# A change to a kernel

A Trainium2 kernel in raw Bass. Each change is traced through the code before it is run; then its result is given, and at the end why.

## The inputs

From the reference program:

~~~python
D_MODEL = 1024
BATCH = 1
SEQ = 512
DEPTH = 2
N_MEM = 256
N_EVEN = (DEPTH + 1) // 2
N_ODD = DEPTH // 2
ALPHA = (2.0 * DEPTH) ** 0.25
BETA = (8.0 * DEPTH) ** -0.25
LN_EPS = 1e-5
NEG = -1e30
POOL_WIDTH = D_MODEL // 2
POOL_WINDOWS = (2, 4, 8, 16)
POOL_GROUP = POOL_WIDTH // len(POOL_WINDOWS)
NSA_HEADS = 8
NSA_KV_HEADS = 2
NSA_HEAD_DIM = (D_MODEL // 2) // NSA_HEADS
NSA_GROUP = NSA_HEADS // NSA_KV_HEADS
CMP_BLOCK = 32
CMP_STRIDE = 16
SEL_BLOCK = 64
SEL_COUNT = 16
WINDOW = 512
Q_BLOCK = 128
N_BRANCH = 3
FORCE_SCORE = 1e4
ROPE_THETA = 500000.0
ROT_DIM = NSA_HEAD_DIM // 4
Q_WIDTH = NSA_HEADS * NSA_HEAD_DIM
KV_WIDTH = NSA_KV_HEADS * NSA_HEAD_DIM
GATE_WIDTH = NSA_HEADS * N_BRANCH
EVEN_SPLITS = (POOL_WIDTH, Q_WIDTH, GATE_WIDTH) + (KV_WIDTH,) * (2 * N_BRANCH)
EVEN_IN_WIDTH = sum(EVEN_SPLITS)
RNN_WIDTH = 1280
RNN_BLOCKS = 10
RNN_BLOCK_W = RNN_WIDTH // RNN_BLOCKS
CONV_WIDTH = 4
LRU_C = 8.0
X_HEADS = 4
X_HEAD_DIM = D_MODEL // X_HEADS
~~~

The reference program's inputs, by name, type and shape:

~~~text
x: float32 [1, 512, 1024]
mem: float32 [1, 256, 1024]
positions: int32 [1, 512]
e_w_in: float32 [1, 1024, 1816]
e_pool_w: float32 [1, 4, 128, 128]
e_pool_scale: float32 [1, 512]
e_cmp_pos_k: float32 [1, 32, 64]
e_cmp_pos_v: float32 [1, 32, 64]
e_cmp_wk: float32 [1, 2048, 64]
e_cmp_wv: float32 [1, 2048, 64]
e_w_out: float32 [1, 1024, 1024]
o_w_in: float32 [1, 1024, 2560]
o_conv_w: float32 [1, 4, 1280]
o_conv_b: float32 [1, 1280]
o_wa: float32 [1, 10, 128, 128]
o_ba: float32 [1, 1280]
o_wx: float32 [1, 10, 128, 128]
o_bx: float32 [1, 1280]
o_lambda: float32 [1, 1280]
o_w_out: float32 [1, 1280, 1024]
x_wq: float32 [2, 1024, 1024]
x_wkv: float32 [2, 1024, 2048]
x_wo: float32 [2, 1024, 1024]
f_w_up: float32 [2, 1024, 5632]
f_w_down: float32 [2, 2816, 1024]
ln_g: float32 [2, 3, 1024]
ln_b: float32 [2, 3, 1024]
~~~

## The kernel

This version passes the check below. Parts that the changes do not touch are left out, as marked.

~~~python
from contextlib import ExitStack
import numpy as np
import concourse.bass as bass
from concourse import mybir
F32 = mybir.dt.float32
F32R = mybir.dt.float32r
BF16 = mybir.dt.bfloat16
I32 = mybir.dt.int32
ALU = mybir.AluOpType
ACT = mybir.ActivationFunctionType
AX = mybir.AxisListType
P = 128
D = 1024
KT = D // P
SEQ = 512
TT = SEQ // P
MEM = 256
MT = MEM // P
DEPTH = 2
ALPHA = (2.0 * DEPTH) ** 0.25
EPS = 1e-5
NEG = -1e30
WINDOWS = (2, 4, 8, 16)
HEADS, KV_HEADS, HD = 8, 2, 64
# ... lines 25 to 38 left out
BANK = 512
RING = 4
C_ID = 0
# ... lines 42 to 44 left out
C_CMASK = C_INVF + HALF
C_ROWOK = C_CMASK + TT * 32
C_END = C_ROWOK + TT
V_POSK, V_POSV = 0, CMP_BLOCK
V_PSCALE = 2 * CMP_BLOCK
V_CONVW = V_PSCALE + 4
V_CONVB = V_CONVW + CONV * RT
V_BA = V_CONVB + RT
V_BX = V_BA + RT
# ... lines 54 to 59 left out
def shape_constants():
# ... lines 61 to 67 left out
    for t in range(TT):
        ends = np.arange(32) * CMP_STRIDE + CMP_BLOCK - 1
        tok = t * P + np.arange(P)
        c[:, C_CMASK + t * 32:C_CMASK + (t + 1) * 32] = np.where(ends[None, :] <= tok[:, None], 0.0, NEG)
        c[:, C_ROWOK + t] = tok >= CMP_BLOCK - 1
# ... lines 73 to 83 stand in the diff
            g += [("oin0", KT, 4, 0), ("oin1", KT, 4, 0), ("ra0", 0, 4, 0), ("ia0", 0, 4, 0)]
            g += [("oin2", KT, 4, 0), ("ra1", 0, 4, 0), ("ia1", 0, 4, 0)]
            g += [("oin3", KT, 4, 0), ("ra2", 0, 2, 0), ("ia2", 0, 2, 0), ("oin4", KT, 4, 0)]
            g += [("oout0", RT, 0, 4), ("oout1", RT, 0, 4)]
        g += [(f"ln{l}0_0", 0, 4, 4), (f"ln{l}0_1", 0, 4, 4)]
        g += [(f"q{l}_0", KT, 4, 0), (f"q{l}_1", KT, 4, 0), (f"xattn{l}", 0, 0, 0)]
        g += [(f"xo{l}_0", 0, 4, 4), (f"xo{l}_1", 0, 4, 4)]
# ... lines 91 to 100 left out
PLAN = plan_groups()
INDEX = {name: i for i, (name, _, _, _) in enumerate(PLAN)}
CHUNK0 = {name: sum(k for _, k, _, _ in PLAN[:i]) for name, i in INDEX.items()}
ACT_BEFORE = {name: sum(a for _, _, a, _ in PLAN[:i]) for name, i in INDEX.items()}
DVE_BEFORE = {name: sum(v for _, _, _, v in PLAN[:i]) for name, i in INDEX.items()}
ACT_AFTER = {name: ACT_BEFORE[name] + PLAN[i][2] for name, i in INDEX.items()}
DVE_AFTER = {name: DVE_BEFORE[name] + PLAN[i][3] for name, i in INDEX.items()}
# ... lines 108 to 116 left out
    qb, b, _, heads = UNITS[u]
    return [(kb, r) for kb in range(1 if b == "cmp" else qb + 1) for r in range(heads)]
PT_BEFORE = [sum((len(unit_blocks(v)) + 3) // 4 for v in range(u)) for u in range(len(UNITS) + 1)]
def hybrid_trunk(nc, a, out):
    ctx = ExitStack()
    with ctx:
# ... lines 123 to 130 left out
        x_res, _ = place("x_res", [P, TT, D], F32)
        fm_hi, _ = place("fm_hi", [P, KT, SEQ], F32R)
        fm_lo, _ = place("fm_lo", [P, KT, SEQ], F32R)
        w_raw, _ = place("w_raw", [P, RING, COLS], F32)
        w_hi, _ = place("w_hi", [P, RING, COLS], F32R)
        w_lo, _ = place("w_lo", [P, RING, COLS], F32R)
        k_mem, _ = place("k_mem", [P, KT, MEM], F32)
        v_mem, o_v = place("v_mem", [P, MT, D], F32)
        consts, _ = place("consts", [P, C_END], F32)
        chan, _ = place("chan", [P, V_END], F32)
        ident_b, _ = place("ident_b", [P, P], BF16)
        causal_b, _ = place("causal_b", [P, P], BF16)
        cmask_b, _ = place("cmask_b", [P, TT, 32], BF16)
        stats, _ = place("stats", [P, TT, 2, 6], F32)
        mv, _ = place("mv", [P, TT, 2], F32)
        lnc, _ = place("lnc", [P, 4, TT], F32)
        negmax, _ = place("negmax", [P, 2, HEADS], F32)
        rowsum, _ = place("rowsum", [P, 2, HEADS], F32)
        weight, _ = place("weight", [P, 2, HEADS], F32)
        gates, _ = place("gates", [P, TT, GATES], F32)
        kcT, _ = place("kcT", [P, KV_HEADS, NCMP], F32)
        vc_tok, _ = place("vc_tok", [NCMP, KV_HEADS * HD], F32)
        trig, _ = place("trig", [P, 2, TT + 1, HALF], F32)
        lru_c, _ = place("lru_c", [P, 2, RT], F32)
        ln_g, o_ln = place("ln_g", [P, D], F32)
        ln_b, _ = place("ln_b", [P, D], F32)
        cur[0] = o_ln + 10 * 2 * P * 4
        m0 = cur[0]
        mem_hi, _ = place("mem_hi", [P, KT, MEM], F32R)
        mem_lo, _ = place("mem_lo", [P, KT, MEM], F32R)
        G = cur[0]
# ... lines 162 to 183 left out
        mem_tok = at("mem_tok", [P, MT, D], F32, G)
# ... lines 185 to 196 left out
        R = m0
# ... lines 198 to 200 left out
        tm = at("tm", [P, 4, SEQ], F32, R + 16512 + 2 * 8192)
# ... lines 202 to 209 left out
        ps = ctx.enter_context(nc.psum_tensor("ps", [P, 8, BANK], F32))
        def sem(name):
            return ctx.enter_context(nc.semaphore(name))
        w_landed = [sem(f"w_landed{i}") for i in range(RING)]
        s_x = [sem(f"s_x{t}") for t in range(TT)]
        s_consts, s_mem, s_rows, s_pos = sem("s_consts"), sem("s_mem"), sem("s_rows"), sem("s_pos")
        s_cmpw, s_poolw, s_lnp, s_wgates, s_posb = sem("s_cmpw"), sem("s_poolw"), sem("s_lnp"), sem("s_wgates"), sem("s_posb")
        s_out = sem("s_out")
        w_rounded, w_split, w_used = sem("w_rounded"), sem("w_split"), sem("w_used")
        filled = sem("filled")
        evac_a, evac_d = sem("evac_a"), sem("evac_d")
        a_chain, d_chain = sem("a_chain"), sem("d_chain")
        tables_ready, cols_ready = sem("tables_ready"), sem("cols_ready")
        ang_ready, trig_ready = sem("ang_ready"), sem("trig_ready")
        pooled_ready, q_ready, kdup_ready, rawpos_ready = sem("pooled_ready"), sem("q_ready"), sem("kdup_ready"), sem("rawpos_ready")
        kcdup_ready = sem("kcdup_ready")
        scored, maxed, exped = sem("scored"), sem("maxed"), sem("exped")
        turned, pt_d, summed, pv_done, o_evac, o_ready = sem("turned"), sem("pt_d"), sem("summed"), sem("pv_done"), sem("o_evac"), sem("o_ready")
# ... lines 228 to 233 stand in the diff
        sp_ready, sp_exp, lru_ready, pads_ready, keep_ready = sem("sp_ready"), sem("sp_exp"), sem("lru_ready"), sem("pads_ready"), sem("keep_ready")
        block = ctx.enter_context(nc.Block())
        ident = consts[:, C_ID:C_ID + P]
        def chunk_sources():
            def rows(w, k, cols, n):
                return [(w[k * P:(k + 1) * P, cols:cols + n], 0, n)]
            for name, steps, _, _ in PLAN:
# ... lines 241 to 270 left out
        LANDS = [0] * RING
        LANDED = []
        for c, pieces in enumerate(CHUNKS):
            LANDS[c % RING] += 16 * len(pieces)
            LANDED.append(LANDS[c % RING])
# ... lines 276 to 282 stand in the diff
            sp.dma_start(consts[:, :], a["consts"]).then_inc(s_consts, 16)
            for t in range(TT):
                sp.dma_start(x_res[:, t, :], a["x"][0, t * P:(t + 1) * P, :]).then_inc(s_x[t], 16)
            sp.dma_start(pos_i[:, 0:TT], a["positions"][0].rearrange("(t p) -> p t", p=P),
                         allow_slow_non_contiguous=True).then_inc(s_pos, 16)
            sp.dma_start(pos_i[0:NCMP, TT:TT + 1],
                         a["positions"][0, CMP_BLOCK - 1:SEQ].rearrange("(n o) -> n o", o=1)[::CMP_STRIDE, :],
                         allow_slow_non_contiguous=True).then_inc(s_pos, 16)
            sp.dma_start(rows_posk[:, 0, :], a["e_cmp_pos_k"][0]).then_inc(s_rows, 16)
            sp.dma_start(rows_posk[:, 1, :], a["e_cmp_pos_k"][0]).then_inc(s_rows, 16)
            sp.dma_start(rows_posv[:, 0, :], a["e_cmp_pos_v"][0]).then_inc(s_rows, 16)
            sp.dma_start(rows_posv[:, 1, :], a["e_cmp_pos_v"][0]).then_inc(s_rows, 16)
            sp.dma_start(rows_ps[:, :], a["e_pool_scale"][0].rearrange("(g p) -> g p", p=P)).then_inc(s_rows, 16)
# ... lines 296 to 301 left out
            def weights(first, last):
                for c in range(first, last):
                    if c >= RING:
                        sp.wait_ge(w_split, c - RING + 1)
                    for src, o, n in CHUNKS[c]:
                        sp.dma_start(w_raw[:, c % RING, o:o + n], src).then_inc(w_landed[c % RING], 16)
# ... lines 308 to 314 stand in the diff
                                 a[name][0].rearrange("(l d) e -> d l e", d=HD)).then_inc(s_cmpw, 16)
# ... lines 316 to 331 stand in the diff
            weights(CHUNK0["oin1"], CHUNK0["oout0"])
# ... lines 333 to 346 stand in the diff
        def _(pool):
            for c in range(len(CHUNKS)):
                s, n = c % RING, WIDTH[c]
# ... lines 350 to 352 left out
        def group_filled(eng, name):
            if PLAN[INDEX[name]][1]:
                eng.wait_ge(w_used, CHUNK0[name] + PLAN[INDEX[name]][1])
            else:
                eng.wait_ge(filled, TURNED[name])
# ... lines 358 to 360 left out
        def bank(name, j):
            return ps[:, 4 * (INDEX[name] % 2) + j, :]
        def fm_target(tile_hi, name, j):
            t, k = 2 * int(name[-1] if name != "tm" else 0) + j // 2, 4 * (j % 2)
            return tile_hi[:, k:k + 4, t * P:(t + 1) * P]
        def quarter(p):
            return p.rearrange("p (k s) -> p k s", s=P)
        @block.tensor
        def _(pe):
            def begin(name):
                i = INDEX[name]
                if i >= 2:
                    before = PLAN[i - 2][0]
                    evacuated(before)
                return 4 * (i % 2)
            def evacuated(name):
                if ACT_AFTER[name]:
                    pe.wait_ge(evac_a, ACT_AFTER[name])
                if DVE_AFTER[name]:
                    pe.wait_ge(evac_d, DVE_AFTER[name])
# ... lines 381 to 388 left out
            def turn_tokens(name, tok, tiles):
                b0 = begin(name)
                for i, t in enumerate(tiles):
                    for k in range(KT):
                        last = turn(ps[:, b0 + 2 * i + k // 4, (k % 4) * P:(k % 4 + 1) * P], tok[:, t, k * P:(k + 1) * P])
                last.then_inc(filled, 1)
            fm = (fm_hi, fm_lo)
            mem = (mem_hi, mem_lo)
            def product(name, act, tokens, feature_major, col0=(0, P, 2 * P, 3 * P), ready=None, order=None):
                b0, steps = begin(name), PLAN[INDEX[name]][1]
                hi, lo = act
# ... lines 400 to 421 left out
            turn_tokens("x1", x_res, (2, 3))
            b0 = begin("small")
            pe.wait_ge(s_rows, 16 * (5 + CONV + 4))
            turn(ps[:, b0, V_POSK:V_POSK + CMP_BLOCK], rows_posk[:, :, :].rearrange("l a d -> l (a d)"), CMP_BLOCK)
            turn(ps[:, b0, V_POSV:V_POSV + CMP_BLOCK], rows_posv[:, :, :].rearrange("l a d -> l (a d)"), CMP_BLOCK)
            turn(ps[:, b0, V_PSCALE:V_PSCALE + 4], rows_ps[:, :], 4)
# ... lines 428 to 433 stand in the diff
            b0 = begin("mix")
            pe.wait_ge(s_poolw, 16)
            pe.wait_ge(pooled_ready, 4)
            for g in range(4):
                last = nc.tensor.matmul(ps[:, b0 + g, :], pool_w[:, g, :], pool_in[:, g, PAD:], start=True, stop=True)
            last.then_inc(filled, 1)
            b0 = begin("tq")
# ... lines 441 to 445 left out
            b0 = begin("tk")
# ... lines 447 to 453 left out
            b0 = begin("cmp")
# ... lines 455 to 466 left out
            b0 = begin("tkc")
# ... lines 468 to 473 left out
            def scores(u):
                qb, b, h0, heads = UNITS[u]
                b0 = 2 * (u % 2)
# ... lines 477 to 481 left out
                for hh in range(h0, h0 + heads):
                    half = slice((hh % 2) * HD, (hh % 2 + 1) * HD)
                    q, g, bank_ = qT[half, hh // 2, qb * P:(qb + 1) * P], hh // GROUP, b0 + hh % 2
                    if b == "cmp":
                        c0 = (hh // 2) * 32
                        last = nc.tensor.matmul(ps[:, bank_, c0:c0 + NCMP], q, kcT[half, g, :], start=False, stop=True,
                                                skip_group_check=True)
                    else:
                        n = (qb + 1) * P
                        nc.tensor.matmul(ps[:, bank_, :n], q, kT[half, BRANCHES.index(b), g, :n], start=True, stop=False,
                                         skip_group_check=True)
# ... lines 493 to 495 left out
            def turn_probs(u):
# ... lines 497 to 500 left out
                for j in range(0, len(blocks), 4):
# ... lines 502 to 504 left out
                    for jj, (kb, r) in enumerate(blocks[j:j + 4]):
                        p = probs_of(u, r)[:, kb * P:kb * P + n]
                        last = nc.tensor.matmul(ps[0:n, 4 + i % 2, jj * P:(jj + 1) * P], p, ident, start=True, stop=True,
                                                is_transpose=True if n == P else None)
# ... lines 509 to 535 left out
            b0 = 4 * (INDEX["to"] % 2)
            for t in range(TT):
                for k in range(4):
                    last = turn(ps[:, b0 + t, k * P:(k + 1) * P], o_tok[:, t, k * P:(k + 1) * P])
# ... lines 540 to 548 stand in the diff
            product("v0_1", mem, MEM, False)
            for l in range(DEPTH):
                if l:
                    def recurrence_gates(n):
# ... lines 553 to 555 left out
                        for i, kind in enumerate(("ra", "ia")):
                            b0 = begin(f"{kind}{n}")
# ... lines 558 to 566 left out
                    product("oin3", fm, SEQ, True)
                    recurrence_gates(2)
                    product("oin4", fm, SEQ, True)
                    for n in (0, 1):
# ... lines 571 to 579 stand in the diff
                product(f"q{l}_1", fm, SEQ, True)
                evacuated(f"q{l}_1")
                def x_scores(u):
                    v = l * TT + u
# ... lines 584 to 606 left out
                for n in (0, 1):
                    b0 = 4 * (INDEX[f"xo{l}_{n}"] % 2)
# ... lines 609 to 623 left out
                product(f"dn{l}_0", (g_hi, g_lo), SEQ, False, ready=lambda k: pe.wait_ge(g_ready, l * FT + k + 1))
# ... lines 625 to 630 left out
        def _(act):
            chain = [0]
            def settle(ins):
                chain[0] += 1
                ins.then_inc(a_chain, 1)
                act.wait_ge(a_chain, chain[0])
            rounded = [0]
            def round_weights(last):
                for c in range(rounded[0], min(last, len(CHUNKS))):
                    s, n = c % RING, WIDTH[c]
                    act.wait_ge(w_landed[s], LANDED[c])
                    if c >= RING:
                        act.wait_ge(w_used, c - RING + 1)
                    nc.scalar.activation(w_hi[:, s, :n], w_raw[:, s, :n], ACT.Copy).then_inc(w_rounded, 1)
                rounded[0] = max(rounded[0], last)
            def round_on(n, name, step=None):
                limit = CHUNK0[name] + (PLAN[INDEX[name]][1] if step is None else step) + RING - 1
                round_weights(min(rounded[0] + n, limit))
            def filled_by(name):
                round_weights(CHUNK0[name] + PLAN[INDEX[name]][1] + RING - 1)
                group_filled(act, name)
# ... lines 652 to 658 stand in the diff
            nc.scalar.activation(chan[:, :], bank("small", 0)[:, 0:V_END], ACT.Copy).then_inc(evac_a, 1)
            act.wait_ge(ang_ready, 1)
            nc.scalar.activation(trig[:, 1, :, :].rearrange("p t f -> p (t f)"), ang[:, 0, :], ACT.Sin).then_inc(trig_ready, 1)
            nc.scalar.activation(trig[:, 0, :, :].rearrange("p t f -> p (t f)"), ang[:, 1, :], ACT.Sin).then_inc(trig_ready, 1)
            act.wait_ge(sp_ready, 1)
            nc.scalar.activation(lru_c[:, 1, :], lru_c[:, 0, :], ACT.Exp).then_inc(sp_exp, 1)
            act.wait_ge(pads_ready, 1)
# ... lines 666 to 671 stand in the diff
            filled_by("ein2")
            for j in range(4):
                nc.scalar.activation(kv_tok[:, j, :], bank("ein2", j), ACT.Copy).then_inc(evac_a, 1)
            filled_by("ein3")
            nc.scalar.activation(gateT[:, :], bank("ein3", 0)[0:GATES, :], ACT.Sigmoid).then_inc(evac_a, 1)
            for n in (0, 1):
                nc.scalar.activation(raw_cmp[:, n, :], bank("ein3", 1 + n), ACT.Copy).then_inc(evac_a, 1)
            filled_by("mix")
            for j in range(4):
                nc.scalar.activation(fm_hi[:, j, :], bank("mix", j), ACT.Copy,
                                     scale=chan[:, V_PSCALE + j:V_PSCALE + j + 1]).then_inc(evac_a, 1)
            filled_by("tq")
            for j in range(4):
                nc.scalar.activation(qT[:, j, :], bank("tq", j), ACT.Copy).then_inc(evac_a, 1)
            filled_by("tk")
            for j in range(4):
                nc.scalar.activation(kT[:, j // 2, j % 2, :], bank("tk", j), ACT.Copy).then_inc(evac_a, 1)
            filled_by("cmp")
            b0 = 4 * (INDEX["cmp"] % 2)
            cmp_banks = ps[0:NCMP, b0:b0 + 2, :]
            nc.scalar.activation(kc_tok[:, :, :], cmp_banks[:, :, 0:HD], ACT.Copy).then_inc(evac_a, 1)
            nc.scalar.activation(vc_tok[:, :].rearrange("n (g d) -> n g d", d=HD), cmp_banks[:, :, HD:2 * HD], ACT.Copy).then_inc(evac_a, 1)
            nc.scalar.activation(gates[:, :, :].rearrange("p t c -> p (t c)"), bank("cmp", 2)[:, 0:TT * GATES], ACT.Copy).then_inc(evac_a, 1)
            filled_by("tkc")
            for g in range(KV_HEADS):
                nc.scalar.activation(kcT[:, g, :], bank("tkc", g)[:, 0:NCMP], ACT.Copy).then_inc(evac_a, 1)
            def exps(u):
                qb, b, h0, heads = UNITS[u]
                act.wait_ge(maxed, u + 1)
                for r in range(heads):
                    hh = h0 + r
                    n, c0 = (NCMP, (hh // 2) * 32) if b == "cmp" else ((qb + 1) * P, 0)
                    last = nc.scalar.activation(probs_of(u, r)[:, :n], ps[:, 2 * (u % 2) + hh % 2, c0:c0 + n], ACT.Exp,
                                                bias=negmax[:, u % 2, r:r + 1], accum_out=rowsum[:, u % 2, r:r + 1])
                last.then_inc(exped, 1)
            for u in range(len(UNITS)):
                if u >= 2:
                    act.wait_ge(summed, u - 1)
                exps(u)
# ... lines 711 to 717 stand in the diff
                    for j in range(4):
                        nc.scalar.activation(k_mem[:, 4 * n + j, :], bank(f"k{l}_{n}", j)[:, :MEM], ACT.Copy).then_inc(evac_a, 1)
            def values_evac(l):
                for n in (0, 1):
                    filled_by(f"v{l}_{n}")
                    for m in range(MT):
                        nc.scalar.activation(v_mem[:, m, 512 * n:512 * (n + 1)], bank(f"v{l}_{n}", m), ACT.Copy).then_inc(evac_a, 1)
            def norm(l, i, spread):
                v = 3 * l + i
# ... lines 727 to 746 stand in the diff
                    def gate_evac(n, meanwhile):
                        first, tiles, name = GATE_SETS[n]
                        if name != "oin2":
                            filled_by(name)
                        for j in range(tiles):
                            i = gates_done[0]
                            nc.scalar.activation(gg[:, :], bank(name, j), ACT.Gelu_apprx_tanh).then_inc(evac_a, 1)
                            act.wait_ge(gg_used, i + 1)
                            nc.scalar.activation(y_hi[:, first + j, :], h[:, first + j, :], ACT.Copy).then_inc(y_hi_ready, 1)
# ... lines 756 to 760 left out
                    def x_evac(n):
# ... lines 762 to 766 left out
                        for j in range(tiles):
                            nc.scalar.activation(x_pad[:, n % 2, j, CONV - 1:], bank(name, b + j), ACT.Copy).then_inc(evac_a, 1)
                    def lru(n, meanwhile):
# ... lines 770 to 774 left out
                        for j in range(tiles):
                            nc.scalar.activation(ra[:, j, :], bank(f"ra{n}", j), ACT.Sigmoid,
                                                 bias=chan[:, V_BA + first + j:V_BA + first + j + 1]).then_inc(evac_a, 1)
                        round_on(1, meanwhile)
                        group_filled(act, f"ia{n}")
                        for j in range(tiles):
                            nc.scalar.activation(ib[:, j, :], bank(f"ia{n}", j), ACT.Sigmoid,
                                                 bias=chan[:, V_BX + first + j:V_BX + first + j + 1]).then_inc(evac_a, 1)
# ... lines 783 to 789 left out
                        for j in range(tiles):
                            nc.scalar.activation(ra[:, j, :], ra[:, j, :], ACT.Exp,
                                                 scale=lru_c[:, 1, first + j:first + j + 1]).then_inc(ta_ready, 1)
                        for j in range(tiles):
                            round_on(1 + (j == 0), meanwhile)
                            act.wait_ge(m2_ready, done + j + 1)
                            nc.scalar.activation(tm[:, j, :], tm[:, j, :], ACT.Sqrt).then_inc(mult_ready, 1)
# ... lines 797 to 815 left out
                def x_exps(u):
# ... lines 817 to 820 left out
                    for r in range(X_HEADS):
                        c0 = (r % 2) * MEM
                        last = nc.scalar.activation(px[:, u % 2, r, :], ps[:, 2 * (u % 2) + r // 2, c0:c0 + MEM], ACT.Exp,
                                                    bias=negmax[:, u % 2, r:r + 1], accum_out=rowsum[:, u % 2, r:r + 1])
# ... lines 825 to 855 left out
        def _(dve):
            chain = [0]
            def settle(ins):
                chain[0] += 1
                ins.then_inc(d_chain, 1)
                dve.wait_ge(d_chain, chain[0])
            def low_part(lo, full, hi, done):
                nc.vector.tensor_tensor(lo, full, hi.bitcast(F32), ALU.subtract).then_inc(done, 1)
            def turn_evac(name, hi, lo):
                for j in range(4):
                    dve.wait_ge(evac_a, ACT_BEFORE[name] + j + 1)
                    low_part(fm_target(lo, name, j), quarter(bank(name, j)), fm_target(hi, name, j), evac_d)
            dve.wait_ge(s_consts, 16)
            nc.vector.tensor_copy(ident_b[:, :], consts[:, C_ID:C_ID + P]).then_inc(tables_ready, 1)
            nc.vector.tensor_copy(causal_b[:, :], consts[:, C_CAUSAL:C_CAUSAL + P]).then_inc(tables_ready, 1)
            nc.vector.tensor_copy(cmask_b[:, :, :].rearrange("p t n -> p (t n)"),
                                  consts[:, C_CMASK:C_CMASK + TT * 32]).then_inc(tables_ready, 1)
# ... lines 873 to 894 left out
            nc.vector.tensor_scalar(ang[:, 1, :], ang[:, 1, :], -1.0, np.pi / 2, ALU.mult, ALU.add).then_inc(ang_ready, 1)
# ... lines 896 to 908 left out
            settle(nc.vector.tensor_scalar(acc, w2, 1.0 / 17, 1.0 / 15, ALU.mult, ALU.add))
            for n in (13, 11, 9, 7, 5, 3, 1):
                settle(nc.vector.tensor_tensor(acc, acc, w2, ALU.mult))
                settle(nc.vector.tensor_scalar(acc, acc, 1.0 / n, None, ALU.add))
            settle(nc.vector.scalar_tensor_tensor(out=acc, in0=acc, scalar=2.0, in1=w, op0=ALU.mult, op1=ALU.mult))
            settle(nc.vector.tensor_scalar(z, lam, -1.0, 0.0, ALU.mult, ALU.max))
            settle(nc.vector.tensor_tensor(acc, acc, z, ALU.add))
# ... lines 916 to 921 stand in the diff
                while sh < win:
                    dst = pool_sum[:, n % 2, :]
                    settle(nc.vector.tensor_tensor(dst[:, PAD:], src[:, PAD:], src[:, PAD - sh:PAD + SEQ - sh], ALU.add))
                    src, sh, n = dst, 2 * sh, n + 1
                u = pool_in[:, g, :]
                settle(nc.vector.tensor_tensor(src[:, PAD:2 * PAD], src[:, PAD:2 * PAD],
                                               consts[:, C_PINV + g * PAD:C_PINV + (g + 1) * PAD], ALU.mult))
                settle(nc.vector.tensor_tensor(u[:, PAD:2 * PAD], src[:, PAD:2 * PAD], u[:, PAD:2 * PAD], ALU.subtract))
                nc.vector.scalar_tensor_tensor(out=u[:, 2 * PAD:], in0=src[:, 2 * PAD:], scalar=1.0 / win, in1=u[:, 2 * PAD:],
                                               op0=ALU.mult, op1=ALU.subtract).then_inc(pooled_ready, 1)
                dve.wait_ge(pooled_ready, g + 1)
            def rotate(x1, x2, cos, sin, tmp, done=None):
# ... lines 934 to 939 left out
                last = nc.vector.tensor_tensor(x2, x2, t0, ALU.add)
# ... lines 941 to 945 left out
            dve.wait_ge(evac_a, ACT_AFTER["ein1"])
# ... lines 947 to 951 left out
            dve.wait_ge(evac_a, ACT_AFTER["ein2"])
# ... lines 953 to 963 left out
            for n in (0, 1):
                dve.wait_ge(evac_a, ACT_BEFORE["ein3"] + 2 + n)
                for part in (0, 1):
                    c0 = (V_POSK, V_POSV)[n] + part * CMP_STRIDE
                    nc.vector.tensor_tensor(raw_pos[:, n, part, :].rearrange("p (b l) -> p b l", l=CMP_STRIDE),
                                            raw_cmp[:, n, :].rearrange("p (b l) -> p b l", l=CMP_STRIDE),
                                            chan[:, c0:c0 + CMP_STRIDE].unsqueeze(1).to_broadcast([P, SEQ // CMP_STRIDE, CMP_STRIDE]),
                                            ALU.add).then_inc(rawpos_ready, 1)
            for j in range(4):
                dve.wait_ge(evac_a, ACT_BEFORE["mix"] + j + 1)
                nc.vector.scalar_tensor_tensor(out=fm_lo[:, j, :], in0=bank("mix", j), scalar=chan[:, V_PSCALE + j:V_PSCALE + j + 1],
                                               in1=fm_hi[:, j, :].bitcast(F32), op0=ALU.mult, op1=ALU.subtract).then_inc(evac_d, 1)
# ... lines 976 to 996 left out
            for u, (qb, b, h0, heads) in enumerate(UNITS):
                n = NCMP if b == "cmp" else P
                blocks = unit_blocks(u)
                for j in range(0, len(blocks), 4):
                    i, m = PT_BEFORE[u] + j // 4, min(4, len(blocks) - j)
                    dve.wait_ge(turned, i + 1)
                    nc.vector.tensor_copy(probsT[0:n, u % 2, j:j + m, :].rearrange("p b q -> p (b q)"),
                                          ps[0:n, 4 + i % 2, 0:m * P]).then_inc(pt_d, 1)
# ... lines 1005 to 1007 left out
                nc.vector.reciprocal(wt, rowsum[:, u % 2, 0:heads]).then_inc(summed, 1)
# ... lines 1009 to 1016 left out
                dst = o_tok[:, qb, h0 * HD:(h0 + heads) * HD]
                if b == "cmp":
                    nc.vector.tensor_tensor(dst.rearrange("p (r d) -> p r d", d=HD), o, wb, ALU.mult).then_inc(o_evac, 1)
                    dve.wait_ge(o_evac, u + 1)
                else:
                    nc.vector.tensor_tensor(o_tmp[:, :].rearrange("p (r d) -> p r d", d=HD), o, wb, ALU.mult).then_inc(o_evac, 1)
                    dve.wait_ge(o_evac, u + 1)
                    added += 1
                    nc.vector.tensor_tensor(dst, dst, o_tmp[:, :], ALU.add).then_inc(o_ready, 1)
                    dve.wait_ge(o_ready, added)
# ... lines 1027 to 1066 stand in the diff
                    dve.wait_ge(s_posb, 16)
                    settle(nc.vector.tensor_copy(keep[:, :], posb[:, :]))
                    settle(nc.vector.tensor_scalar(keep[:, :], keep[:, :], 0.0, None, ALU.not_equal))
                    def conv(n):
                        first, tiles, name, b = RG_SETS[n]
# ... lines 1072 to 1082 left out
                    def lru(n):
# ... lines 1084 to 1086 left out
                        for j in range(tiles):
# ... lines 1088 to 1093 left out
                            nc.vector.scalar_tensor_tensor(out=tm[:, j, :], in0=gg[:, :], scalar=1.0, in1=tm[:, j, :],
                                                           op0=ALU.add, op1=ALU.mult).then_inc(m2_ready, 1)
                            dve.wait_ge(m2_ready, done + j + 1)
                        for j in range(tiles):
                            dve.wait_ge(mult_ready, done + j + 1)
                            settle(nc.vector.tensor_tensor(ib[:, j, :], ib[:, j, :], tm[:, j, :], ALU.mult))
                            nc.vector.tensor_tensor_scan(h[:, first + j, :], ra[:, j, :], ib[:, j, :], 0.0,
                                                         ALU.mult, ALU.add).then_inc(h_ready, 1)
                        dve.wait_ge(h_ready, done + tiles)
                    gates_done = [0]
                    def outputs(n):
                        first, tiles, name = GATE_SETS[n]
                        for j in range(tiles):
# ... lines 1107 to 1109 left out
                            nc.vector.tensor_tensor(hj, hj, gg[:, :], ALU.mult).then_inc(gg_used, 1)
# ... lines 1111 to 1115 left out
                    lru(0)
                    outputs(0)
                    conv(2)
                    lru(1)
# ... lines 1120 to 1126 stand in the diff
                    s = ps[:, 2 * (u % 2):2 * (u % 2) + 2, :].rearrange("p b (h m) -> p (b h) m", m=MEM)
                    nc.vector.tensor_reduce(negmax[:, u % 2, 0:X_HEADS], s, AX.X, ALU.max, negate=True).then_inc(x_maxed, 1)
                x_max(0)
                for u in range(TT):
# ... lines 1131 to 1138 left out
                    nc.vector.tensor_tensor(px[:, u % 2, :, :], px[:, u % 2, :, :], wt.unsqueeze(2).to_broadcast([P, X_HEADS, MEM]),
                                            ALU.mult).then_inc(x_scaled, 1)
                    dve.wait_ge(x_turned, MT * v + 1)
                    nc.vector.tensor_copy(pxT[:, 0, :, u * P:(u + 1) * P], quarter(ps[:, 4, :])).then_inc(xpt_d, 1)
                for n in (0, 1):
                    name = f"xo{l}_{n}"
# ... lines 1145 to 1151 stand in the diff
                    group_filled(dve, name)
                    for j in (0, 1):
                        i = l * FT + 2 * n + j
                        dve.wait_ge(evac_a, ACT_BEFORE[name] + j + 1)
                        if i >= 2:
                            dve.wait_ge(g_ready, i - 1)
                            dve.wait_ge(g_hi_ready, i - 1)
                        nc.vector.tensor_tensor(gf[:, j, :], silu[:, j, :], bank(name, 2 + j), ALU.mult).then_inc(evac_d, 1)
                    for j in (0, 1):
# ... lines 1161 to 1167 stand in the diff
          "o_w_out", "x_wq", "x_wkv", "x_wo", "f_w_up", "f_w_down", "ln_g", "ln_b"]
def kernel(**inputs):
    import concourse.bacc as bacc
# ... lines 1171 to 1181 left out
~~~

## The check

Each version is built for the chip and then run in the instruction-level simulator with its race detector on. The run must end, and the outputs must be finite and agree with the reference within bounds. A version can fail by a data race, a semaphore race, a deadlock, NaN or inf, wrong values, a read of memory that it has not written, or a refusal by the build. The simulator fills memory that was never written with NaN and refuses most reads of bytes that still belong to an earlier tile.

## Change 1, to the kernel above

~~~diff
--- before.py
+++ after.py
@@ -73,11 +73,10 @@
     return c
 def plan_groups():
     g = [("x0", 0, 4, 4), ("x1", 0, 4, 4), ("small", 0, 1, 0)]
-    g += [("ein0", KT, 4, 0), ("ein1", KT, 4, 0), ("ein2", KT, 4, 0), ("ein3", KT, 3, 0)]
+    g += [("ein0", KT, 4, 0), ("tm", 0, 4, 4), ("ein1", KT, 4, 0), ("ein2", KT, 4, 0), ("ein3", KT, 3, 0)]
     g += [("mix", 0, 4, 4), ("tq", 0, 4, 0), ("tk", 0, 4, 0), ("cmp", 0, 3, 0), ("tkc", 0, 2, 0)]
     g += [("attn", 0, 0, 0), ("to", 0, 4, 4)]
     g += [("eout0", KT, 0, 4), ("eout1", KT, 0, 4)]
-    g += [("tm", 0, 4, 4)]
     g += [("k0_0", KT, 4, 0), ("k0_1", KT, 4, 0), ("v0_0", KT, 2, 0), ("v0_1", KT, 2, 0)]
     for l in range(DEPTH):
         if l:
@@ -228,6 +227,7 @@
         x_scored, x_maxed, x_exped, x_scaled = sem("x_scored"), sem("x_maxed"), sem("x_exped"), sem("x_scaled")
         x_turned, xpt_d, xpt_a = sem("x_turned"), sem("xpt_d"), sem("xpt_a")
         ln_var, ln_sd, ln_coef, ln_norm, x_ready = sem("ln_var"), sem("ln_sd"), sem("ln_coef"), sem("ln_norm"), sem("x_ready")
+        tile_turned, x_whole = sem("tile_turned"), sem("x_whole")
         g_hi_ready, g_ready = sem("g_hi_ready"), sem("g_ready")
         conv_ready, ta_ready, m2_ready, mult_ready, h_ready = sem("conv_ready"), sem("ta_ready"), sem("m2_ready"), sem("mult_ready"), sem("h_ready")
         gg_used, y_hi_ready, y_ready = sem("gg_used"), sem("y_hi_ready"), sem("y_ready")
@@ -276,7 +276,7 @@
         WIDTH = [sum(n for _, _, n in pieces) for pieces in CHUNKS]
         TURNED = {}
         for name, steps, na, nd in PLAN:
-            if steps == 0 and "attn" not in name:
+            if steps == 0 and "attn" not in name and name[:2] != "ln":
                 TURNED[name] = len(TURNED) + 1
         @block.sync
         def _(sp):
@@ -308,7 +308,9 @@
             def ln_params(l, i):
                 sp.dma_start(ln_g[:, :], a["ln_g"][l, i].partition_broadcast(P)).then_inc(s_lnp, 16)
                 sp.dma_start(ln_b[:, :], a["ln_b"][l, i].partition_broadcast(P)).then_inc(s_lnp, 16)
-            weights(0, CHUNK0["ein1"])
+            weights(0, RING)
+            sp.dma_start(mem_tok[:, :, :], a["mem"][0].rearrange("(t p) d -> p t d", p=P)).then_inc(s_mem, 16)
+            weights(RING, CHUNK0["ein1"])
             for half in (0, 1):
                 for n, name in enumerate(("e_cmp_wk", "e_cmp_wv")):
                     sp.dma_start(cmp_w[half * HD:(half + 1) * HD, n, :, :],
@@ -316,16 +318,14 @@
             sp.dma_start(pool_w[:, :, :], a["e_pool_w"][0].rearrange("g c d -> c g d")).then_inc(s_poolw, 16)
             ln_params(0, 0)
             weights(CHUNK0["ein1"], CHUNK0["k0_0"])
-            sp.wait_ge(evac_d, DVE_AFTER["to"])
-            sp.dma_start(mem_tok[:, :, :], a["mem"][0].rearrange("(t p) d -> p t d", p=P)).then_inc(s_mem, 16)
             weights(CHUNK0["k0_0"], CHUNK0["q0_1"])
-            sp.wait_ge(x_ready, TT * 1)
+            sp.wait_ge(x_whole, TT * 1)
             ln_params(0, 1)
             weights(CHUNK0["q0_1"], CHUNK0["up0_1"])
-            sp.wait_ge(x_ready, TT * 2)
+            sp.wait_ge(x_whole, TT * 2)
             ln_params(0, 2)
             weights(CHUNK0["up0_1"], CHUNK0["oin1"])
-            sp.wait_ge(x_ready, TT * 3)
+            sp.wait_ge(x_whole, TT * 3)
             sp.dma_start(w_gates[:, 0, :, :], a["o_wa"][0].rearrange("h i j -> i h j")).then_inc(s_wgates, 16)
             sp.dma_start(w_gates[:, 1, :, :], a["o_wx"][0].rearrange("h i j -> i h j")).then_inc(s_wgates, 16)
             sp.dma_start(posb[:, :], a["positions"][0].partition_broadcast(P)).then_inc(s_posb, 16)
@@ -333,14 +333,14 @@
             sp.wait_ge(filled, TURNED["ia2"])
             ln_params(1, 0)
             weights(CHUNK0["oout0"], CHUNK0["q1_1"])
-            sp.wait_ge(x_ready, TT * 4)
+            sp.wait_ge(x_whole, TT * 4)
             ln_params(1, 1)
             weights(CHUNK0["q1_1"], CHUNK0["up1_1"])
-            sp.wait_ge(x_ready, TT * 5)
+            sp.wait_ge(x_whole, TT * 5)
             ln_params(1, 2)
             weights(CHUNK0["up1_1"], len(CHUNKS))
             for t in range(TT):
-                sp.wait_ge(x_ready, TT * 5 + t + 1)
+                sp.wait_ge(x_whole, TT * 5 + t + 1)
                 sp.dma_start(out[0, t * P:(t + 1) * P, :], x_res[:, t, :]).then_inc(s_out, 16)
             sp.wait_ge(s_out, 16 * TT)
         @block.gpsimd
@@ -428,6 +428,8 @@
             turn(ps[:, b0, V_CONVW:V_END], rows_rg[:, :], V_END - V_CONVW).then_inc(filled, 1)
             evacuated("x1")
             product("ein0", fm, SEQ, True)
+            pe.wait_ge(s_mem, 16)
+            turn_tokens("tm", mem_tok, (0, 1))
             product("ein1", fm, SEQ, False)
             product("ein2", fm, SEQ, False)
             product("ein3", fm, SEQ, True, (0, GATES, GATES + P))
@@ -540,9 +542,6 @@
             last.then_inc(filled, 1)
             product("eout0", fm, SEQ, False, ready=lambda k: evacuated(("mix", "to")[k // 4]) if k % 4 == 0 else None)
             product("eout1", fm, SEQ, False)
-            pe.wait_ge(s_mem, 16)
-            turn_tokens("tm", mem_tok, (0, 1))
-            evacuated("tm")
             product("k0_0", mem, MEM, True)
             product("k0_1", mem, MEM, True)
             product("v0_0", mem, MEM, False)
@@ -571,9 +570,20 @@
                         product(f"oout{n}", (y_hi, y_lo), SEQ, False, order=Y_ORDER,
                                 ready=None if n else lambda k: pe.wait_ge(y_ready, k + 1))
                 def turn_normed(i):
-                    for n in (0, 1):
-                        pe.wait_ge(x_ready, TT * (3 * l + i) + 2 * n + 2)
-                        turn_tokens(f"ln{l}{i}_{n}", x_res, (2 * n, 2 * n + 1))
+                    v = 3 * l + i
+                    pe.wait_ge(s_lnp, 32 * (v + 1))
+                    ones = consts[0:1, C_ROWOK + 1:C_ROWOK + 2].to_broadcast([1, P])
+                    for t in range(TT):
+                        if t % 2 == 0:
+                            b0 = begin(f"ln{l}{i}_{t // 2}")
+                        pe.wait_ge(x_ready, TT * v + t + 1)
+                        for k in range(KT):
+                            dst = ps[:, b0 + 2 * (t % 2) + k // 4, (k % 4) * P:(k % 4 + 1) * P]
+                            nc.tensor.matmul(dst, x_res[:, t, k * P:(k + 1) * P], ident, start=True, stop=False,
+                                             is_transpose=True, skip_group_check=True)
+                            last = nc.tensor.matmul(dst, ln_b[0:1, k * P:(k + 1) * P], ones, start=False, stop=True,
+                                                    skip_group_check=True)
+                        last.then_inc(tile_turned, 1)
                     evacuated(f"ln{l}{i}_1")
                 turn_normed(0)
                 product(f"q{l}_0", fm, SEQ, True)
@@ -652,7 +662,9 @@
             def turn_evac(name, hi):
                 filled_by(name)
                 for j in range(4):
-                    nc.scalar.activation(fm_target(hi, name, j), quarter(bank(name, j)), ACT.Copy).then_inc(evac_a, 1)
+                    copy_turned(name, hi, j)
+            def copy_turned(name, hi, j):
+                nc.scalar.activation(fm_target(hi, name, j), quarter(bank(name, j)), ACT.Copy).then_inc(evac_a, 1)
             turn_evac("x0", fm_hi)
             turn_evac("x1", fm_hi)
             filled_by("small")
@@ -666,6 +678,7 @@
             filled_by("ein0")
             for j in range(4):
                 nc.scalar.activation(pool_in[:, j, PAD:], bank("ein0", j), ACT.Copy).then_inc(evac_a, 1)
+            turn_evac("tm", mem_hi)
             filled_by("ein1")
             for j in range(4):
                 nc.scalar.activation(q_tok[:, j, :], bank("ein1", j), ACT.Copy, scale=HD ** -0.5).then_inc(evac_a, 1)
@@ -711,7 +724,6 @@
             filled_by("to")
             for t in range(TT):
                 nc.scalar.activation(fm_hi[:, 4:8, t * P:(t + 1) * P], quarter(bank("to", t)), ACT.Copy).then_inc(evac_a, 1)
-            turn_evac("tm", mem_hi)
             def keys_evac(l):
                 for n in (0, 1):
                     filled_by(f"k{l}_{n}")
@@ -727,20 +739,26 @@
                 last = (("eout1", "oout1")[l], f"wo{l}_1", f"dn{l}_1")[i]
                 round_weights(CHUNK0[last] + PLAN[INDEX[last]][1] + RING - 1)
                 if spread:
-                    round_weights(rounded[0] + 5)
-                act.wait_ge(ln_var, v + 1)
-                nc.scalar.activation(lnc[:, 1, :], lnc[:, 0, :], ACT.Sqrt).then_inc(ln_sd, 1)
-                if spread:
-                    round_weights(rounded[0] + 1)
-                act.wait_ge(ln_coef, v + 1)
-                for t in range(TT):
-                    if spread and t:
+                    round_weights(rounded[0] + 4)
+                settle(nc.scalar.activation(lnc[:, 1, 0:1], consts[:, C_ROWOK + 1:C_ROWOK + 2], ACT.Sqrt))
+                for p in (0, 1):
+                    act.wait_ge(ln_var, 2 * v + p + 1)
+                    nc.scalar.activation(lnc[:, 1, 2 * p:2 * p + 2], lnc[:, 0, 2 * p:2 * p + 2], ACT.Sqrt).then_inc(ln_sd, 1)
+                    if spread:
                         round_weights(rounded[0] + 1)
-                    nc.scalar.activation(x_res[:, t, :], x_res[:, t, :], ACT.Identity, scale=lnc[:, 2, t:t + 1],
-                                         bias=lnc[:, 3, t:t + 1]).then_inc(ln_norm, 1)
+                    act.wait_ge(ln_coef, 2 * v + p + 1)
+                    for t in (2 * p, 2 * p + 1):
+                        nc.scalar.activation(x_res[:, t, :], x_res[:, t, :], ACT.Identity, scale=lnc[:, 2, t:t + 1],
+                                             bias=lnc[:, 3, t:t + 1]).then_inc(ln_norm, 1)
+                        if spread:
+                            round_weights(rounded[0] + 1)
             def norm_turned(l, i):
-                turn_evac(f"ln{l}{i}_0", fm_hi)
-                turn_evac(f"ln{l}{i}_1", fm_hi)
+                for n in (0, 1):
+                    name = f"ln{l}{i}_{n}"
+                    round_weights(CHUNK0[name] + RING - 1)
+                    for j in range(4):
+                        act.wait_ge(tile_turned, TT * (3 * l + i) + 2 * n + j // 2 + 1)
+                        copy_turned(name, fm_hi, j)
             for l in range(DEPTH):
                 if l:
                     gates_done = [0]
@@ -916,6 +934,7 @@
             nc.vector.tensor_scalar(lru_c[:, 0, :], acc, 8.0, None, ALU.mult)
             nc.vector.tensor_scalar(lru_c[:, 1, :], acc, -8.0, None, ALU.mult).then_inc(lru_ready, 1)
             dve.wait_ge(lru_ready, 1)
+            turn_evac("tm", mem_hi, mem_lo)
             for g, win in enumerate(WINDOWS):
                 dve.wait_ge(evac_a, ACT_BEFORE["ein0"] + g + 1)
                 src, sh, n = pool_in[:, g, :], 1, 0
@@ -1027,40 +1046,69 @@
             for t in range(TT):
                 dve.wait_ge(evac_a, ACT_BEFORE["to"] + t + 1)
                 low_part(fm_lo[:, 4:8, t * P:(t + 1) * P], quarter(bank("to", t)), fm_hi[:, 4:8, t * P:(t + 1) * P], evac_d)
-            def residual(names):
-                for n, name in enumerate(names):
-                    group_filled(dve, name)
-                    for t in range(TT):
-                        xs = x_res[:, t, 512 * n:512 * (n + 1)]
-                        nc.vector.scalar_tensor_tensor(out=xs, in0=xs, scalar=ALPHA, in1=bank(name, t), op0=ALU.mult,
-                                                       op1=ALU.add).then_inc(evac_d, 1)
+            def add_residual(n, name, t):
+                xs = x_res[:, t, 512 * n:512 * (n + 1)]
+                dve.wait_ge(x_whole, whole[0])
+                nc.vector.scalar_tensor_tensor(out=xs, in0=xs, scalar=ALPHA, in1=bank(name, t), op0=ALU.mult,
+                                               op1=ALU.add).then_inc(evac_d, 1)
+            def half_stats(n, name, t):
+                dve.wait_ge(evac_d, DVE_BEFORE[name] + t + 1)
+                return nc.vector.bn_stats(stats[:, t, n, :], x_res[:, t, 512 * n:512 * (n + 1)])
+            whole = [0]
             def norm(l, i, names):
                 v = 3 * l + i
+                group_filled(dve, names[0])
                 for t in range(TT):
-                    for n in (0, 1):
-                        dve.wait_ge(evac_d, DVE_BEFORE[names[n]] + t + 1)
-                        last = nc.vector.bn_stats(stats[:, t, n, :], x_res[:, t, 512 * n:512 * (n + 1)])
-                settle(last)
+                    add_residual(0, names[0], t)
                 for t in range(TT):
-                    last = nc.vector.bn_aggr(mv[:, t, :], stats[:, t, :, :].rearrange("p a b -> p (a b)"))
-                settle(last)
-                nc.vector.tensor_scalar(lnc[:, 0, :], mv[:, :, 1], EPS, None, ALU.add).then_inc(ln_var, 1)
-                dve.wait_ge(ln_sd, v + 1)
-                settle(nc.vector.reciprocal(lnc[:, 2, :], lnc[:, 1, :]))
-                nc.vector.scalar_tensor_tensor(out=lnc[:, 3, :], in0=mv[:, :, 0], scalar=-1.0, in1=lnc[:, 2, :],
-                                               op0=ALU.mult, op1=ALU.mult).then_inc(ln_coef, 1)
+                    half_stats(0, names[0], t)
+                group_filled(dve, names[1])
+                def variances(p):
+                    for t in (2 * p, 2 * p + 1):
+                        last = half_stats(1, names[1], t)
+                    settle(last)
+                    for t in (2 * p, 2 * p + 1):
+                        last = nc.vector.bn_aggr(mv[:, t, :], stats[:, t, :, :].rearrange("p a b -> p (a b)"))
+                    settle(last)
+                    nc.vector.tensor_scalar(lnc[:, 0, 2 * p:2 * p + 2], mv[:, 2 * p:2 * p + 2, 1], EPS, None,
+                                            ALU.add).then_inc(ln_var, 1)
+                def coefficients(p):
+                    c = slice(2 * p, 2 * p + 2)
+                    dve.wait_ge(ln_sd, 2 * v + p + 1)
+                    settle(nc.vector.reciprocal(lnc[:, 2, c], lnc[:, 1, c]))
+                    nc.vector.scalar_tensor_tensor(out=lnc[:, 3, c], in0=mv[:, c, 0], scalar=-1.0, in1=lnc[:, 2, c],
+                                                   op0=ALU.mult, op1=ALU.mult).then_inc(ln_coef, 1)
+                def gain(t):
+                    dve.wait_ge(ln_norm, TT * v + t + 1)
+                    nc.vector.tensor_tensor(x_res[:, t, :], x_res[:, t, :], ln_g[:, :], ALU.mult).then_inc(x_ready, 1)
+                def bias(t):
+                    nc.vector.tensor_tensor(x_res[:, t, :], x_res[:, t, :], ln_b[:, :], ALU.add).then_inc(x_whole, 1)
+                add_residual(1, names[1], 0)
+                add_residual(1, names[1], 1)
+                variances(0)
+                add_residual(1, names[1], 2)
+                coefficients(0)
+                add_residual(1, names[1], 3)
+                variances(1)
                 dve.wait_ge(s_lnp, 32 * (v + 1))
-                for t in range(TT):
-                    dve.wait_ge(ln_norm, TT * v + t + 1)
-                    settle(nc.vector.tensor_tensor(x_res[:, t, :], x_res[:, t, :], ln_g[:, :], ALU.mult))
-                    nc.vector.tensor_tensor(x_res[:, t, :], x_res[:, t, :], ln_b[:, :], ALU.add).then_inc(x_ready, 1)
-                if (l, i) != (DEPTH - 1, 2):
+                gain(0)
+                coefficients(1)
+                if (l, i) == (DEPTH - 1, 2):
+                    for t in range(TT):
+                        if t:
+                            gain(t)
+                        dve.wait_ge(x_ready, TT * v + t + 1)
+                        bias(t)
+                else:
+                    for t in range(1, TT):
+                        gain(t)
                     turn_evac(f"ln{l}{i}_0", fm_hi, fm_lo)
                     turn_evac(f"ln{l}{i}_1", fm_hi, fm_lo)
+                    for t in range(TT):
+                        bias(t)
+                whole[0] += TT
             for l in range(DEPTH):
                 if l == 0:
-                    residual(("eout0", "eout1"))
-                    turn_evac("tm", mem_hi, mem_lo)
                     norm(0, 0, ("eout0", "eout1"))
                 if l:
                     nc.vector.memset(x_pad[:, :, :, 0:CONV - 1].rearrange("p i j c -> p (i j) c"), 0.0).then_inc(pads_ready, 1)
@@ -1120,7 +1168,6 @@
                     outputs(1)
                     lru(2)
                     outputs(2)
-                    residual(("oout0", "oout1"))
                     norm(1, 0, ("oout0", "oout1"))
                 def x_max(u):
                     dve.wait_ge(x_scored, l * TT + u + 1)
@@ -1145,7 +1192,6 @@
                     for j in range(4):
                         dve.wait_ge(evac_a, ACT_BEFORE[name] + j + 1)
                         low_part(fm_lo[:, 4 * n + j, :], bank(name, j), fm_hi[:, 4 * n + j, :], evac_d)
-                residual((f"wo{l}_0", f"wo{l}_1"))
                 norm(l, 1, (f"wo{l}_0", f"wo{l}_1"))
                 for n in range(FT // 2):
                     name = f"up{l}_{n}"
@@ -1161,7 +1207,6 @@
                         i = l * FT + 2 * n + j
                         dve.wait_ge(g_hi_ready, i + 1)
                         low_part(g_lo[:, 2 * n + j, :], gf[:, j, :], g_hi[:, 2 * n + j, :], g_ready)
-                residual((f"dn{l}_0", f"dn{l}_1"))
                 norm(l, 2, (f"dn{l}_0", f"dn{l}_1"))
 INPUTS = ["x", "mem", "positions", "e_w_in", "e_pool_w", "e_pool_scale", "e_cmp_pos_k", "e_cmp_pos_v", "e_cmp_wk",
           "e_cmp_wv", "e_w_out", "o_w_in", "o_conv_w", "o_conv_b", "o_wa", "o_ba", "o_wx", "o_bx", "o_lambda",
~~~

### Trace

1. Hunks in order.
- PLAN: `tm` moves between `ein0` and `ein1`, so the bank parity of `ein1` to `eout1` flips.
- Semaphores: `tile_turned` and `x_whole` are added.
- TURNED: the `ln` groups are dropped.
- sync: the `mem_tok` load comes early without its wait, and the `x_ready` waits become `x_whole`.
- tensor: `tm` is turned after `ein0`, `evacuated("tm")` is removed, and `turn_normed` adds `ln_b` in PSUM.
- scalar: `copy_turned`, early `tm`, a Sqrt into `lnc[:, 1, 0:1]`, norm in two pairs, and waits on `tile_turned`.
- vector: early `tm`, with residual, stats, coefficients, gain and bias interleaved; the old `residual` calls go.

2. Indices: x0=0, x1=1, small=2, ein0=3, tm=4, ein1=5, ein2=6, ein3=7, mix=8, tq=9, tk=10, cmp=11, tkc=12, attn=13, to=14, eout0=15, eout1=16, k0_0=17. From 17 on nothing shifts. `tm` has 0 steps, so the other groups' CHUNK0 and LANDED stay unchanged. `begin("tm")` waits for `small` (banks 0-3); `begin("ein1")` waits for `ein0` (banks 4-7). ACT evacuates ein0, tm, ein1, and DVE does x0, x1, tm, mix. Both match PLAN, so ACT_BEFORE and DVE_BEFORE agree.

3. Do the flipped banks collide in attention? `to` now takes banks 0-3, the score banks. Turning the last probabilities depends on exps that have read those banks, and `to` reads the finished `o_tok`. `eout0` takes 4-7, used by `turned` and, presumably, the PV output; these precede the final `o_tok`. `tkc` now lies in banks 0 and 1, where `scores(0)` writes. The branch `if b == "cmp"` writes `o_tok` first and the others add, so unit 0 is a cmp unit reading `kcT`, which ACT fills from the tkc banks. Its matmul depends on that evacuation. The exact waits are left out, so no fault follows.

4. TURNED: x0 1, x1 2, small 3, tm 4, mix 5. PE increments `filled` in that order. The `ln` groups increment only `tile_turned`, and their evacuation waits on it, so `filled` stays consistent.

5. Removed `evacuated("tm")`: does `k0_0` read unfinished mem halves? `begin("k0_0")` waits for DVE_AFTER["eout0"], which includes the 4 tm increments. Each low part waited for ACT's high part. That closes it.

6. Early `mem_tok`, at G. The old wait protected bytes used up to `to`. Which early tensors share G is in lines 162-196, left out. PE reads `mem_tok` before `ein1`; the ACT writes of `q_tok`, `kv_tok` and later follow `turn_evac("tm")`, so those would be ordered. Whether position, row or pool tensors overlap is not shown. `mem_hi` and `mem_lo` lie below G and keep their contents until layer 1.

7. Early `tm` progress: ACT's `filled_by("tm")` rounds to chunk 8+3, last c=10, needing `w_used` 7, which ein0 supplies. DVE waits for ACT only after `lru_ready`, before the pool loop, which already needed ein0's evacuation. No cycle.

8. Bias matmul: stationary `ln_b[0:1, 128]`, moving ones `[1,128]`, K=1, output 128 features by 128 tokens, each row `ln_b[feature]`. `C_ROWOK + 1` is column t=1, tokens 128 to 255, all ≥31, so 1.0. Partition 0 on both sides and F32 on both sides are legal. Does it accumulate? The Trainium skill (PSUM) says an fp32 transpose sets the written bits, and a matmul without first_mm adds there. The next k clears the bank's bits, but the earlier slice already has its bias and its data stay. Correct.

9. `ln_b` lifetime: PE waits `s_lnp` 32*(v+1), both DMAs whole. The next load waits `x_whole`. Except in the last norm, `bias` follows both `turn_evac`, hence `evac_a`, `tile_turned` and PE's reads. The same chain orders `bias` after PE's `x_res` read and after `gain`. The last norm waits `x_ready` explicitly and has no turn.

10. DVE norm, v=0. `whole[0]` is 0, so the wait passes; after each norm it rises by 4, equal to the four biases. `evac_d` order is names[0] t=0..3, then names[1] t=0..3. `half_stats(1, t)` waits DVE_BEFORE+t+1; variances(0) follows residuals 0 and 1, and variances(1) follows 2 and 3. A settle on the last bn_stats covers both halves, as Vector is FIFO. `ln_var` is 1 then 2, `ln_sd` 1, 2, `ln_coef` 1, 2; for v=5 they reach 11 and 12.

11. Cycle between `gain(0)` and `coefficients(1)`? `gain(0)` needs ACT's tile 0, which needs only `ln_coef` 2v+1. ACT then does tile 1 and waits `ln_var` 2v+2, already issued by `variances(1)`, and its Sqrt releases `coefficients(1)`. No cycle. ACT writes tiles 0 and 1 while DVE touches tiles 2 and 3 and lnc columns 2 and 3: disjoint.

12. Dummy Sqrt: writes `lnc[:, 1, 0]`. The previous reciprocal was settled before the `ln_coef` ACT had waited for, and the new value is overwritten after a settle. Its input column exists from `s_consts`.

13. Rounding count under `spread`: before 5+1+3=9, now 4+3+3=10. With L the end of the last product, rounded starts at L+3 and ends at L+13; chunk L+12 needs `w_used` L+9, where L+8 sufficed before. Does PE get there? For l=0, i=0: `k0_0` gives L+8, and `k0_1`'s first chunk gives L+9. `begin("k0_1")` waits DVE_AFTER["eout1"], met because ACT's last round comes after `ln_coef` 2v+2, past all residuals. Earlier rounds need at most L+8, and `begin("k0_0")` needs only the eout0 residuals. Closed for this norm. A later `spread` norm with only 8 chunks before its turn would hang; its place in PLAN is left out.

14. ACT `norm_turned`: tile t fills banks b0+2*(t%2) and the next; copies j wait on tile 2n+j//2. PE meanwhile writes the other two banks, so no bank is shared. `fm_hi` is rewritten after earlier PE products, which completed in order. DVE's low part waits ACT's j-th copy.

15. Output stores wait `x_whole` 20+t+1, raised by `bias(t)` in order. Correct values leave.

16. Weighing: no printed line gives a fault. The riskiest new access is the bias matmul reading `ln_b` against its reload, closed by `bias` following `turn_evac` before `x_whole`. The remaining risk is the hidden overlap at G (a race or NaN) and the tenth rounding. The forecast is a pass.

Verdict before the run: it passes the check (chance of passing: 75 in 100).

### Result

The version passed the check.

## Why change 1 passed

A near version deadlocked:

~~~text
DeadlockException: Deadlock detected!
simulate(): machine quiescent with 30 timeline(s) still parked — deadlock:
  core 0 I-10802: parked on SemWait { wait: SyncWait { sync_type: semaphore, id: 120, ant_name: Some("w_used"), wait_mode: sem_ge_imm, wait_value: Some(49), wait_reg: None }, receive_overhead_ns: 8 }
  core 0 I-13599: parked on SemWait { wait: SyncWait { sync_type: semaphore, id: 152, ant_name: Some("ln_sd"), wait_mode: sem_ge_imm, wait_value: Some(1), wait_reg: None }, receive_overhead_ns: 7 }
[cut]
~~~

From that version to this one (the hunks that bear on the fault; 4 others are left out):

~~~diff
--- before.py
+++ after.py
@@ -74,9 +74,8 @@
 def plan_groups():
     g = [("x0", 0, 4, 4), ("x1", 0, 4, 4), ("small", 0, 1, 0)]
-    g += [("ein0", KT, 4, 0), ("ein1", KT, 4, 0), ("ein2", KT, 4, 0), ("ein3", KT, 3, 0)]
+    g += [("ein0", KT, 4, 0), ("tm", 0, 4, 4), ("ein1", KT, 4, 0), ("ein2", KT, 4, 0), ("ein3", KT, 3, 0)]
     g += [("mix", 0, 4, 4), ("tq", 0, 4, 0), ("tk", 0, 4, 0), ("cmp", 0, 3, 0), ("tkc", 0, 2, 0)]
     g += [("attn", 0, 0, 0), ("to", 0, 4, 4)]
     g += [("eout0", KT, 0, 4), ("eout1", KT, 0, 4)]
-    g += [("tm", 0, 4, 4)]
     g += [("k0_0", KT, 4, 0), ("k0_1", KT, 4, 0), ("v0_0", KT, 2, 0), ("v0_1", KT, 2, 0)]
     for l in range(DEPTH):
@@ -430,4 +429,6 @@
             evacuated("x1")
             product("ein0", fm, SEQ, True)
+            pe.wait_ge(s_mem, 16)
+            turn_tokens("tm", mem_tok, (0, 1))
             product("ein1", fm, SEQ, False)
             product("ein2", fm, SEQ, False)
@@ -542,7 +543,4 @@
             product("eout0", fm, SEQ, False, ready=lambda k: evacuated(("mix", "to")[k // 4]) if k % 4 == 0 else None)
             product("eout1", fm, SEQ, False)
-            pe.wait_ge(s_mem, 16)
-            turn_tokens("tm", mem_tok, (0, 1))
-            evacuated("tm")
             product("k0_0", mem, MEM, True)
             product("k0_1", mem, MEM, True)
@@ -937,4 +935,5 @@
             nc.vector.tensor_scalar(lru_c[:, 1, :], acc, -8.0, None, ALU.mult).then_inc(lru_ready, 1)
             dve.wait_ge(lru_ready, 1)
+            turn_evac("tm", mem_hi, mem_lo)
             for g, win in enumerate(WINDOWS):
                 dve.wait_ge(evac_a, ACT_BEFORE["ein0"] + g + 1)
@@ -1057,5 +1056,5 @@
                 return nc.vector.bn_stats(stats[:, t, n, :], x_res[:, t, 512 * n:512 * (n + 1)])
             whole = [0]
-            def norm(l, i, names, meanwhile=None):
+            def norm(l, i, names):
                 v = 3 * l + i
                 group_filled(dve, names[0])
@@ -1091,6 +1090,4 @@
                 coefficients(0)
                 add_residual(1, names[1], 3)
-                if meanwhile:
-                    meanwhile()
                 variances(1)
                 dve.wait_ge(s_lnp, 32 * (v + 1))
@@ -1113,5 +1110,5 @@
             for l in range(DEPTH):
                 if l == 0:
-                    norm(0, 0, ("eout0", "eout1"), lambda: turn_evac("tm", mem_hi, mem_lo))
+                    norm(0, 0, ("eout0", "eout1"))
                 if l:
                     nc.vector.memset(x_pad[:, :, :, 0:CONV - 1].rearrange("p i j c -> p (i j) c"), 0.0).then_inc(pads_ready, 1)
~~~

A tight place is `norm(0, 0)`. Before its real Sqrt, ACT runs `round_weights(rounded[0] + 4)`. Chunks 0 to 47 end with `eout1`, so 51 are already rounded. The four extra are chunks 51 to 54, needing `w_used` 48 to 51. Values from 49 up come only from `k0_0`.

In the near version PE ran `evacuated("tm")` before `k0_0`, while DVE evacuated `tm` in `meanwhile()`, after `coefficients(0)`. That waits for `ln_sd`, which ACT raises only after rounding. The message fits: `w_used` 49 (chunk 52, likely ACT) and `ln_sd` 1 (likely DVE).

Removing `evacuated("tm")` alone would leave a second edge. With `tm` between `eout1` and `k0_0`, `begin("k0_0")` waited for `eout1`, whose last residual also follows `coefficients(0)` (traced, not run).

The new PLAN entry makes `PLAN[i - 2]` equal `eout0`. All its residuals precede any `ln_sd` wait, and DVE now finishes `tm` before the pool loop. `k0_0` can raise `w_used` to 56. `k0_1` is needed only for chunk 60, which wants 57, after every `eout1` residual.

The rule comes from the code's waits, and the two printed waits of the message fit the cycle (PE's own wait is not among them): no engine may wait for a weight use that PE raises only after waiting for that engine's later signal.

On a chip. No chip run of this version is shown, and a pass in the simulator leaves that open.

The trace in hindsight. The forecast was right. Steps 5 and 13 decided it: `begin("k0_0")` waits for `eout0`, and the rounding demand stays within reach. Their counts recheck with L = 48: rounding ends at 61, and chunk 60 needs 57.

Step 11 is false in "needs only `ln_coef` 2v+1". In this spread norm ACT also rounds chunks 51 to 55 first, needing `w_used` up to 52. Step 13 supplies that missing edge. Step 16 named the `ln_b` reload as riskiest, whereas the near run broke on the rounding cycle.

Steps 3 and 6 rested on left-out lines, including the unit list and the layouts at G and `m0`. The pass settles both for this check, and also step 13's doubt about later spread norms.

To carry over. When a group moves in a two-deep bank plan or weight rounding is placed ahead of a signal, work out the highest weight-use count awaited and follow the product that supplies it through its bank-reuse wait, to see whether it needs that same signal.
